# A change to a kernel

A Trainium2 kernel in Tile. Each change is traced through the code before it is run; then its result is given, and at the end why.

## The inputs

From the reference program:

~~~python
D_MODEL = 1024
BATCH = 1
SEQ = 256
DEPTH = 2
CHUNK = 64
D_MIX = D_MODEL
CONV_GROUPS = 8
CONV_GROUP_DIM = 64
W_CONV = CONV_GROUPS * CONV_GROUP_DIM
CONV_K = 3
LRU_HEADS = 8
LRU_HEAD_DIM = 64
W_LRU = LRU_HEADS * LRU_HEAD_DIM
LRU_CONV_K = 4
RG_C = 8.0
D_IN_TOT = 3 * W_CONV + 2 * W_LRU
D_FF = 3584
N_EXPERTS = 8
TOP_K = 2
N_DENSE = (DEPTH + 1) // 2
N_MOE = DEPTH // 2
EPS = 1e-6
kernel_name = "hybrid_shortconv_rglru_moe_trunk"
_drawn_inputs = setup_inputs
def setup_inputs(seed: int = 0) -> dict:
    key = jax.random.key(seed)
    ks = jax.random.split(key, 24)
    f32 = jnp.float32
    nrm = lambda k, shape, fan_in: jax.random.normal(k, shape, f32) * (fan_in ** -0.5)
    u = jax.random.uniform(ks[11], (DEPTH, W_LRU), f32, minval=0.9, maxval=0.999)
    a0 = u ** (1.0 / RG_C)
    lam = jnp.log(a0) - jnp.log1p(-a0)
    return {
        "x": jax.random.normal(ks[0], (BATCH, SEQ, D_MODEL), f32),
        "norm_mix": 1.0 + 0.02 * jax.random.normal(ks[1], (DEPTH, D_MODEL), f32),
        "norm_ffn": 1.0 + 0.02 * jax.random.normal(ks[2], (DEPTH, D_MODEL), f32),
        "norm_final": 1.0 + 0.02 * jax.random.normal(ks[3], (D_MODEL,), f32),
        "w_in": nrm(ks[4], (DEPTH, D_MODEL, D_IN_TOT), D_MODEL),
        "conv_w": nrm(ks[5], (DEPTH, CONV_K, W_CONV), CONV_K),
        "lru_conv_w": nrm(ks[6], (DEPTH, LRU_CONV_K, W_LRU), LRU_CONV_K),
        "lru_conv_b": 0.02 * jax.random.normal(ks[7], (DEPTH, W_LRU), f32),
        "lru_wa": nrm(ks[8], (DEPTH, LRU_HEADS, LRU_HEAD_DIM, LRU_HEAD_DIM), LRU_HEAD_DIM),
        "lru_ba": 0.02 * jax.random.normal(ks[9], (DEPTH, W_LRU), f32),
        "lru_wx": nrm(ks[10], (DEPTH, LRU_HEADS, LRU_HEAD_DIM, LRU_HEAD_DIM), LRU_HEAD_DIM),
        "lru_bx": 0.02 * jax.random.normal(ks[12], (DEPTH, W_LRU), f32),
        "lru_lambda": lam,
        "w_out": nrm(ks[13], (DEPTH, D_MIX, D_MODEL), D_MIX),
        "ffn_w_gate": nrm(ks[14], (N_DENSE, D_MODEL, D_FF), D_MODEL),
        "ffn_w_up": nrm(ks[15], (N_DENSE, D_MODEL, D_FF), D_MODEL),
        "ffn_w_down": nrm(ks[16], (N_DENSE, D_FF, D_MODEL), D_FF),
        "w_router": nrm(ks[17], (N_MOE, D_MODEL, N_EXPERTS), D_MODEL),
        "moe_w_gate": nrm(ks[18], (N_MOE, N_EXPERTS, D_MODEL, D_FF), D_MODEL),
        "moe_w_up": nrm(ks[19], (N_MOE, N_EXPERTS, D_MODEL, D_FF), D_MODEL),
        "moe_w_down": nrm(ks[20], (N_MOE, N_EXPERTS, D_FF, D_MODEL), D_FF),
    }
def setup_inputs(seed=0):
    import zlib
    import numpy as np
    out = dict(_drawn_inputs(seed))
    spreads = {}
    factors = {'norm_final': 8.996, 'lru_ba': 26.99, 'lru_bx': 8.0}
    for name, (base, spread) in spreads.items():
        noise = np.random.default_rng([zlib.crc32(name.encode()), seed]).standard_normal(out[name].shape)
        drawn = base * np.exp(spread * noise) if base else spread * noise
        out[name] = __import__('jax').numpy.asarray(drawn.astype(out[name].dtype))
    for name, factor in factors.items():
        out[name] = (out[name] * factor).astype(out[name].dtype)
    return out
~~~

## The kernel

This version passes the check below. Parts that the changes do not touch are left out, as marked.

~~~python
from contextlib import ExitStack
import concourse.bass as bass
import concourse.tile as tile
from concourse import mybir
from concourse._compat import with_exitstack
F32 = mybir.dt.float32
F16 = mybir.dt.float16
I32 = mybir.dt.int32
AF = mybir.ActivationFunctionType
OP = mybir.AluOpType
PSUM = bass.MemoryType.PSUM
P = 128
T = 256
D = 1024
KD = D // P
NE = 8
NG = 14
CAP = 80
EPS = 1e-6
SX = 16.0
SY = 4.0
SW = 256.0
IN_SCALE = 1.0 / (SX * SW)
OUT_SCALE = 1.0 / (SY * SW)
RAW = 11
PAIRS = 5
SPLIT = 9
MOE = 28 + 3 * NG
SPARE = (("gw", "ig"), ("a", "th"), ("cs", "r"))
LEAD = (7.0, 3.0)
FIRST_SPARE = MOE + 9 + RAW
TOGETHER = FIRST_SPARE + len(SPARE)
_SMALL = {}
_n = 0
for _name, _w in (("nm", 16), ("nf", 16), ("nl", 8), ("cw", 24), ("lw", 32), ("lb", 8), ("ba", 8),
                  ("bx", 8), ("lam", 8), ("wr", 64)):
    _SMALL[_name] = (_n, _n + _w)
    _n += _w
NSMALL = _n
NORMS = 40
@with_exitstack
def trunk(ctx: ExitStack, tc: tile.TileContext, x, w, we, small, gates, last, out):
    nc = tc.nc
    V, S, PE, G = nc.vector, nc.scalar, nc.tensor, nc.gpsimd
    const = ctx.enter_context(tc.tile_pool(name="const", bufs=1))
    rawp = ctx.enter_context(tc.tile_pool(name="rawp", bufs=PAIRS))
    spl = ctx.enter_context(tc.tile_pool(name="spl", bufs=SPLIT))
    wk = ctx.enter_context(tc.tile_pool(name="wk", bufs=1))
    pp = ctx.enter_context(tc.tile_pool(name="pp", bufs=4, space=PSUM))
    def t4(n, shape=(P, 4, T), dt=F32, **kw):
        return wk.tile(list(shape), dt, name=n, tag=n, **kw)
    def mm(shape=(P, 2, T), dt=F32):
        return pp.tile(list(shape), dt, name="mm", tag="mm", bufs=4)
    def acc(shape=(P, 2, T), dt=F32):
        return pp.tile(list(shape), dt, name="acc", tag="acc", bufs=4)
    xT = t4("xT", (P, KD, T))
    for k in range(0, KD, 2):
        nc.sync.dma_start(xT[:, k:k + 2], x[:, k:k + 2])
    sm = const.tile([P, NSMALL], F32, name="sm")
    nc.sync.dma_start(sm[:, :NORMS], small[:, :NORMS])
    par = {n: sm[:, a:b] for n, (a, b) in _SMALL.items()}
    raw, parts = {}, {}
    state = {"loaded": 0, "split": 0, "experts": False}
    NT = MOE + 3 * NG * NE
    def load(upto):
        while state["loaded"] < min(upto, NT, NT if state["experts"] else FIRST_SPARE):
            i = state["loaded"]
            at = i - FIRST_SPARE
            if 0 <= at < len(SPARE):
                raw[i] = [(slice(j * 1024, (j + 1) * 1024), t4(n, (P, 1024))) for j, n in enumerate(SPARE[at])]
            else:
                t = space(i)
                raw[i] = [(sl, t[:, sl]) for sl in pieces(i)]
            if i >= TOGETHER and i + 1 < NT - 2:
                raw[i + 1] = [(slice(0, 2048), space(i + 1))]
                nc.sync.dma_start(state["pair"], we[(i - MOE + 1) // 2].rearrange("p h c -> p (h c)"))
                state["loaded"] += 2
                continue
            for sl, t in raw[i]:
                nc.sync.dma_start(t, (w[i] if i < MOE else we[(i - MOE + 1) // 2][:, (i - MOE + 1) % 2])[:, sl])
            state["loaded"] += 1
    def space(i):
        if i == MOE + 18:
            return state["half"][:, :2048]
        if i == MOE + 19:
            return t4("extra", (P, 2048))
        k = (i + (i >= TOGETHER)) % 2
        if k == 0:
            state["pair"] = rawp.tile([P, 4096], F32, name="raw")
        if i == MOE + 4:
            state["half"] = state["pair"]
        return state["pair"][:, k * 2048:(k + 1) * 2048]
    def pieces(i):
        n = 2 if i in (0, NT - 2, NT - 1) else 1
        return [slice(j * 2048 // n, (j + 1) * 2048 // n) for j in range(n)]
    def split_pieces(r, t, step=2048):
        for sl, src in r:
            n = sl.stop - sl.start
            for k in range(0, n, step):
                to = slice(sl.start + k, sl.start + min(k + step, n))
                yield t[:, 0, to], t[:, 1, to], src[:, k:min(k + step, n)]
    def heads(r, t, step=2048):
        for hi, _, src in split_pieces(r, t, step):
            S.activation(hi, src, AF.Copy, scale=SW)
    def tails(r, t, step=2048):
        for hi, lo, src in split_pieces(r, t, step):
            V.scalar_tensor_tensor(lo, src, SW, hi, op0=OP.mult, op1=OP.subtract)
    def split_tile(i, r):
        t = spl.tile([P, 2, 2048], F16, name="hl")
        for piece in split_pieces(r, t):
            hi, lo, src = piece
            S.activation(hi, src, AF.Copy, scale=SW)
            V.scalar_tensor_tensor(lo, src, SW, hi, op0=OP.mult, op1=OP.subtract)
        parts[i] = [t[:, 0], t[:, 1]]
    def whole(i):
        return i >= MOE and ((i - MOE) % 6 == 5 or i == FIRST_SPARE)
    def split(upto):
        while state["split"] < min(upto, NT):
            i = state["split"]
            load(i + 1)
            if whole(i):
                parts[i] = [t[:, k:k + D] for _, t in raw.pop(i) for k in range(0, t.shape[1], D)]
            else:
                split_tile(i, raw.pop(i))
            state["split"] += 1
            load(i + 1 + RAW)
    def gate_weights(l):
        t = t4("gw", (P, 2, 4, P))
        nc.sync.dma_start(t, gates[:, l])
        return t
    load(3)
    nc.sync.dma_start(sm[:, NORMS:], small[:, NORMS:])
    load(4)
    gw = {0: gate_weights(0)}
    load(RAW)
    jp = const.tile([P, P], I32, name="jp")
    G.iota(jp, pattern=[[1, P]], base=0, channel_multiplier=-1)
    identf = const.tile([P, P], F32, name="identf")
    V.tensor_scalar(identf, jp, 0.0, None, op0=OP.is_equal)
    onesf = const.tile([P, 1], F32, name="onesf")
    V.memset(onesf, 1.0)
    early = const.tile([P, 1], F32, name="early")
    S.activation(early, onesf, AF.Sqrt)
    nsp = const.tile([P, 8], F32, name="nsp")
    psp = const.tile([P, 8], F32, name="psp")
    lws = const.tile([P, 32], F32, name="lws")
    wrg = const.tile([P, KD, NE], F32, name="wrg")
    def constants():
        lam = par["lam"]
        lt = const.tile([P, 6, 8], F32, name="lt")
# ... lines 151 to 169 left out
    def squares(ssq, sqs):
        V.tensor_tensor(sqs[0], sqs[0], sqs[1], op=OP.add)
        V.tensor_tensor(sqs[0][:, 0:2], sqs[0][:, 0:2], sqs[0][:, 2:4], op=OP.add)
        V.tensor_tensor(ssq, sqs[0][:, 0], sqs[0][:, 1], op=OP.add)
    def rows(sqs):
        ms = acc((P, 2))
        for n, sq in enumerate(sqs):
            for c in range(2):
                PE.matmul(ms[:, c:c + 1], sq[:, c * P:(c + 1) * P], onesf, start=(n == 0 and c == 0),
                          stop=(n == len(sqs) - 1), skip_group_check=True)
        sd = wk.tile([P, 2], F32, name="sd", bufs=2)
        r = wk.tile([P, 2], F32, name="rn", bufs=2)
        V.tensor_scalar(sd, ms, 1.0 / (D * SX * SX), EPS / (SX * SX), op0=OP.mult, op1=OP.add)
        S.activation(sd, sd, AF.Sqrt)
        V.reciprocal(r, sd)
        return r, sd
    def spread(cols, o):
        for c in range(2):
            PE.transpose(o[:, c * P:(c + 1) * P], cols[:, c:c + 1].to_broadcast([P, P]), identf)
    def limited(sd):
        sdl = wk.tile([P, 2], F32, name="sdl", bufs=2)
        rl = wk.tile([P, 2], F32, name="rl", bufs=2)
        V.tensor_scalar(sdl, sd, 1.0 / (8.0 * SX), None, op0=OP.max)
        V.reciprocal(rl, sdl)
        o = mm((P, T))
        spread(rl, o)
        rs = wk.tile([P, T], F32, name="rs", bufs=2)
        S.activation(rs, o, AF.Copy)
        nrm["rs"], nrm["sdl"] = rs, sdl
    def chunk(h, k, gcol, scale):
        xs = wk.tile([P, T], F32, name="xs", bufs=2)
        V.scalar_tensor_tensor(xs, xT[:, k], gcol[:, k:k + 1], scale, op0=OP.mult, op1=OP.mult)
        S.activation(h[:, 0, k], xs, AF.Copy)
        V.tensor_tensor(h[:, 1, k], xs, h[:, 0, k], op=OP.subtract)
    def first_norm(gcol):
        sqs = [t4("uc"), t4("ge")]
        for k in range(KD):
            S.activation(sqs[k // 4][:, k % 4], xT[:, k], AF.Square)
            if k % 2:
                V.tensor_tensor(sqs[k // 4][:, k % 4], sqs[k // 4][:, k % 4 - 1], sqs[k // 4][:, k % 4], op=OP.add)
# ... lines 210 to 217 left out
    def residual(accs, gcol):
# ... lines 219 to 225 left out
        def sums():
            ssq = wk.tile([P, T], F32, name="ssq")
            squares(ssq, sqs)
            r, sd = rows([ssq])
            q = wk.tile([P, 2], F32, name="q", bufs=2)
            V.scalar_tensor_tensor(q, r, IN_SCALE, nrm["sdl"], op0=OP.mult, op1=OP.mult)
            got["q"], got["sd"] = q, sd
        def finish():
            o = acc((P, T))
            spread(got["q"], o)
            nrm["rr"] = wk.tile([P, T], F32, name="rr", bufs=2)
            S.activation(nrm["rr"], o, AF.Copy)
            return got["sd"]
        return h, sums, finish
    def both(row):
        return row[:, None, :].to_broadcast([P, 2, T])
    def mm3(o, wt, cols, a_hi, a_lo, start, stop):
        PE.matmul(o, wt[0][:, cols], a_hi, start=start, stop=False, skip_group_check=True)
        PE.matmul(o, wt[0][:, cols], a_lo, start=False, stop=False, skip_group_check=True)
        PE.matmul(o, wt[1][:, cols], a_hi, start=False, stop=stop, skip_group_check=True)
    pos = {"t": 0}
    def take(n=1):
        i = pos["t"]
        pos["t"] += n
        return list(range(i, i + n))
    def proj(h, look):
        (i,) = take()
        split(i + 1)
        wt = parts.pop(i)
        o = mm()
        for k in range(KD):
            for c in range(2):
                mm3(o[:, c], wt, slice(k * 256 + c * P, k * 256 + (c + 1) * P), h[:, 0, k], h[:, 1, k],
                    start=(k == 0 and c == 0), stop=(k == KD - 1))
        split(i + 1 + look)
        return o
    def mixer(l, h, sums, finish, later):
# ... lines 263 to 296 left out
        if rr is not None:
            rr2 = wk.tile([P, T], F32, name="rr2")
            V.tensor_tensor(rr2, rr, rr, op=OP.mult)
        cs = t4("cs")
        def c_gate(s):
            o = proj(h, 2)
            sl = slice(2 * s, 2 * s + 2)
            if rr is not None:
                V.tensor_tensor(cs[:, sl], o, both(rr2), op=OP.mult)
            else:
                S.activation(cs[:, sl], o, AF.Copy, scale=IN_SCALE * IN_SCALE)
# ... lines 308 to 330 left out
        yb = wk.tile([P, 2, 4, T], F16, name="yb", tag="ge")
# ... lines 332 to 347 left out
        yc = wk.tile([P, 2, 4, T], F16, name="yc", tag="cs")
# ... lines 349 to 356 left out
        for n, kk in enumerate((4, 6, 0, 2)):
# ... lines 358 to 363 left out
            for q, d in order:
                y, k = (yb, kk + q - 4) if kk >= 4 else (yc, kk + q)
                mm3(accs[d // 2][:, d % 2], wt, slice(q * D + d * P, q * D + (d + 1) * P), y[:, 0, k], y[:, 1, k],
                    start=(n == 0 and q == 0 and d % 2 == 0), stop=(n == 3 and q == 1))
            split(i + 3)
        return accs
    def gate_up(ig, iu, h, n, between=None):
        if isinstance(iu, int) and iu < MOE:
            split(iu + 1)
        wts = [parts.pop(ig), parts.pop(iu)]
        if 4 * n <= 512:
            banks = [mm((P, 2, 2, n))]
            o = [[banks[0][:, a, c] for c in range(2)] for a in range(2)]
            first = {(0, 0)}
        else:
            banks = [mm((P, 2, n)) for _ in range(2)]
            o = [[banks[c][:, a] for c in range(2)] for a in range(2)]
            first = {(0, 0), (0, 1)}
        for a in range(2):
            for k in range(KD):
                for c in range(2):
                    mm3(o[a][c], wts[a], slice(k * 256 + c * P, k * 256 + (c + 1) * P), h(0, k), h(1, k),
                        start=(k == 0 and (a, c) in first), stop=(k == KD - 1))
            if a == 0 and between is not None:
                between()
        return banks
    def hidden(banks, n, hd, rr=None, tags=("ssq", "rr2")):
        for b, bank in enumerate(banks):
            if rr is not None:
                gu = wk.tile([P, 2, T], F32, name="gu", tag=("uc", "ge")[b])
                V.tensor_tensor(gu, bank, both(rr), op=OP.mult)
                bank, scale, sg, hf = gu, 1.0, gu[:, 0], gu[:, 1]
            else:
                shape = list(bank.shape[:1]) + list(bank.shape[2:])
                scale = IN_SCALE
                sg, hf = [wk.tile(shape, F32, name=f"sg{i}", tag=t) for i, t in enumerate(tags)]
            S.activation(sg, bank[:, 0], AF.Silu, scale=scale)
            if hd.dtype == F32:
                V.scalar_tensor_tensor(hd, bank[:, 1], scale * SY * SW, sg, op0=OP.mult, op1=OP.mult)
                continue
            V.scalar_tensor_tensor(hf, bank[:, 1], scale * SY, sg, op0=OP.mult, op1=OP.mult)
            sl = slice(0, 2) if len(banks) == 1 else b
            S.activation(hd[:, 0, sl], hf, AF.Copy)
            V.tensor_tensor(hd[:, 1, sl], hf, hd[:, 0, sl], op=OP.subtract)
        return hd
    def ffn(l, h, sums, finish, later):
        hh = lambda part, k: h[:, part, k]
        accs = []
        def down(g, i, hd):
            split(i + 1)
            wt = parts.pop(i)
            if g == 0:
                accs.extend(acc() for _ in range(4))
            order = [(c, d) for c in range(2) for d in range(KD)]
            if g == NG - 1:
                order = [(c, d) for d in range(KD) for c in range(2)]
            for c, d in order:
                mm3(accs[d // 2][:, d % 2], wt, slice(c * D + d * P, c * D + (d + 1) * P), hd[:, 0, c], hd[:, 1, c],
                    start=(g == 0 and c == 0 and d % 2 == 0), stop=(g == NG - 1 and c == 1))
        def space(g):
            return wk.tile([P, 2, 2, T], F16, name="hd", tag=("cs", "a", "th")[g % 3])
        waiting = []
        for g in range(NG):
            ig, iu, idn = take(3)
            banks = gate_up(ig, iu, hh, T, finish if g == 1 else None)
            split(idn + 1 + 3)
            if g == 0:
                sums()
                held = (banks, idn)
                continue
            if g == 1:
                waiting.append((0, held[1], hidden(held[0], T, space(0), nrm["rr"])))
                later()
            hd = hidden(banks, T, space(g), nrm["rr"])
            waiting.append((g, idn, hd))
            if 0 < g < NG - 1:
                down(*waiting.pop(0))
        while waiting:
            down(*waiting.pop(0))
        return accs
    def moe(l, accs, extra_load):
        base = pos["t"]
        state["experts"] = True
        split(MOE + 8)
        load(FIRST_SPARE + len(SPARE))
        gcol = par["nf"][:, l * 8:(l + 1) * 8]
        B = lambda n, *s, dt=F32: wk.tile([P, *s], dt, name=n)
        half = D // 2
        def yts(c, q):
            return xT[:, 4 * q + c:4 * q + c + 3:2]
        hg = wk.tile([P, 2, 2, D], F16, name="hg", tag="h")
        lg, slot, sel = B("lg", 2, NE), B("slot", 2, NE), B("sel", 2, NE, dt=F16)
        rS = B("rS", 2)
        def another(i, step):
            t = spl.tile([P, 2, 2048], F16, name="hl")
            parts[i] = [t[:, 0], t[:, 1]]
            return list(split_pieces(raw.pop(i), t, step))
        def head(piece):
            S.activation(piece[0], piece[2], AF.Copy, scale=SW)
        def tail(piece):
            V.scalar_tensor_tensor(piece[1], piece[2], SW, piece[0], op0=OP.mult, op1=OP.subtract)
        def routing():
            for piece in another(MOE + 8, 1024):
                head(piece)
                tail(piece)
            ninth = another(MOE + 9, 1024)
            logit = mm((P, 2, NE))
            ssq = wk.tile([P, T], F32, name="ssq")
            xg = [t4("uc"), t4("ge")]
            sqs = {}
            def residual_chunk(d):
                V.scalar_tensor_tensor(xT[:, d], accs[d // 2][:, d % 2], OUT_SCALE, xT[:, d], op0=OP.mult, op1=OP.add)
                for c in range(2):
                    PE.matmul(logit[:, c], xT[:, d, c * P:(c + 1) * P], wrg[:, d], start=(d == 0 and c == 0),
                              stop=(d == KD - 1), skip_group_check=True)
            def square(d):
                sqs[d] = ssq if d == 0 else wk.tile([P, T], F32, name="sq", tag=("xs", "rs", "rr")[d % 3], bufs=2)
                S.activation(sqs[d], xT[:, d], AF.Square)
            def weighted(a, b):
                for d in range(a, b):
                    S.activation(xg[d // 4][:, d % 4], xT[:, d], AF.Copy, scale=gcol[:, d:d + 1])
            def add(d):
                V.tensor_tensor(ssq, ssq, sqs[d], op=OP.add)
            for p in range(4):
                for d in (2 * p, 2 * p + 1):
                    residual_chunk(d)
                for d in (2 * p, 2 * p + 1):
                    square(d)
                for d in (2 * p - 2, 2 * p - 1):
                    if d > 0:
                        add(d)
                if p < 2:
                    weighted(2 * p, 2 * p + 2)
            weighted(4, 8)
            for d in (6, 7):
                add(d)
            above, same = B("above", 2, NE, NE), B("same", 2, NE, NE)
            rk, sd = B("rk", 2, NE), wk.tile([P, 2], F32, name="sd", bufs=2)
            ms = acc((P, 2))
            for c in range(2):
                PE.matmul(ms[:, c:c + 1], ssq[:, c * P:(c + 1) * P], onesf, start=(c == 0), stop=True,
                          skip_group_check=True)
            V.tensor_copy(lg, logit)
# ... lines 507 to 518 left out
            def turn(q, c):
                tr = turned[q, c] = (acc if (q, c) == (1, 1) else mm)((P, half))
                for z in range(4):
                    PE.transpose(tr[:, z * P:(z + 1) * P], xg[q][:, z, c * P:(c + 1) * P], identf)
                S.activation(hg[:, c, 0, q * half:(q + 1) * half], tr, AF.Copy, scale=rS[:, c:c + 1])
            def rest(q, c):
                sl = slice(q * half, (q + 1) * half)
                V.scalar_tensor_tensor(hg[:, c, 1, sl], turned[q, c], rS[:, c:c + 1], hg[:, c, 0, sl], op0=OP.mult,
                                       op1=OP.subtract)
# ... lines 528 to 538 left out
            for q in range(2):
                gather_products(0, q)
                gather_parts(0, q)
            for c in range(2):
                rest(1, c)
            for q in range(2, 4):
                gather_products(0, q)
                gather_parts(0, q)
            for piece in ninth:
                head(piece)
                tail(piece)
            S.activation(B("warm", 1), identf[:, 0:1], AF.Silu)
            load(MOE + 10 + RAW + len(SPARE))
        lists, got, hes = {}, {}, {}
        def gather_lists(e):
            lists[e] = wk.tile([P, 2, CAP], F16, name="oh", tag="rs", bufs=2)
            for c in range(2):
                V.tensor_scalar(lists[e][:, c], iota1, slot[:, c, e:e + 1], None, op0=OP.is_equal)
            hes[e] = wk.tile([P, KD, 2, CAP], F16, name="he", tag=("uc", "ge")[e % 2])
        def gather_products(e, q):
            o = got[e, q] = mm((P, 2, 2, CAP))
            for z in range(2):
                k = 2 * q + z
                for part in range(2):
                    for c in range(2):
                        PE.matmul(o[:, z, part], hg[:, c, part, k * P:(k + 1) * P], lists[e][:, c],
                                  start=(z == 0 and part == 0 and c == 0), stop=(c == 1), skip_group_check=True)
        def gather_parts(e, q):
            S.activation(hes[e][:, 2 * q:2 * q + 2], got.pop((e, q)), AF.Copy)
        comb = B("comb", 2, NE)
        def softmax():
            mx, ex, sv = B("mx", 2), B("ex", 2, NE), B("sv", 2)
            V.tensor_reduce(mx, lg, axis=mybir.AxisListType.X, op=OP.max)
            V.tensor_tensor(ex, lg, mx[:, :, None].to_broadcast([P, 2, NE]), op=OP.subtract)
            for c in range(2):
                V.tensor_scalar(ex[:, c], ex[:, c], rS[:, c:c + 1], 1.0 / SX, op0=OP.mult, op1=OP.mult)
            S.activation(ex, ex, AF.Exp)
            V.tensor_tensor(ex, ex, sel, op=OP.mult)
            V.tensor_reduce(sv, ex, axis=mybir.AxisListType.X, op=OP.add)
            V.reciprocal(sv, sv)
            V.tensor_scalar(sv, sv, 1.0 / SY, None, op0=OP.mult)
            V.tensor_tensor(comb, ex, sv[:, :, None].to_broadcast([P, 2, NE]), op=OP.mult)
        most, mx1, mxi, each = B("most", NE), B("mx1", 1), B("mxi", 1, dt=I32), B("each", NE, dt=I32)
        def lengths():
            total = mm((P, NE))
            for c in range(2):
                PE.matmul(total, onesq, sel[:, c], start=(c == 0), stop=(c == 1))
            V.tensor_copy(most, total)
            V.tensor_reduce(mx1, most, axis=mybir.AxisListType.X, op=OP.max)
            V.tensor_copy(mxi, mx1)
            V.tensor_copy(each, most)
        def turn_back(q):
            o = mm((P, 2, T))
            for c in range(2):
                for z in range(2):
                    PE.transpose(o[:, c, z * P:(z + 1) * P], xT[:, 2 * q + z, c * P:(c + 1) * P], identf)
            S.activation(xT[:, 2 * q:2 * q + 2], o, AF.Copy)
        sgt, back = {}, {}
        def scatter_turn(e):
            back[e] = mm((CAP, T))
            for c in range(2):
                PE.matmul(back[e][:, c * P:(c + 1) * P], lists[e][:, c], identh, start=(c == 0), stop=(c == 1),
                          skip_group_check=True)
        def scatter_copy(e):
            sgt[e] = wk.tile([CAP, T], F16, name="sgt", tag="rr", bufs=2)
            S.activation(sgt[e], back.pop(e), AF.Copy)
        steps = [(e, g) for e in range(NE) for g in range(NG)]
        eaccs = {}
        def down(e, g, i, hd):
            wt = parts.pop(i)
            if g == 0:
                eaccs[e] = [acc((CAP, half)) for _ in range(2)]
            if whole(i):
                for c in range(2):
                    for q in range(2):
                        PE.matmul(eaccs[e][q], hd[:, c], wt[c][:, q * half:(q + 1) * half], start=(g == 0 and c == 0),
                                  stop=(g == NG - 1 and c == 1), skip_group_check=True)
                return
            for c in range(2):
                for part, wpart in ((0, 0), (0, 1), (1, 0)):
                    for q in range(2):
                        PE.matmul(eaccs[e][q], hd[:, part, c], wt[wpart][:, c * D + q * half:c * D + (q + 1) * half],
                                  start=(g == 0 and c == 0 and part == 0 and wpart == 0),
                                  stop=(g == NG - 1 and c == 1 and part == 1), skip_group_check=True)
        def evacuate(e):
            ye = wk.tile([CAP, 2, D], F16, name="ye", tag="r")
            for q in range(2):
                sl = slice(q * half, (q + 1) * half)
                S.activation(ye[:, 0, sl], eaccs[e][q], AF.Copy, scale=OUT_SCALE * SY)
                V.scalar_tensor_tensor(ye[:, 1, sl], eaccs[e][q], OUT_SCALE * SY, ye[:, 0, sl], op0=OP.mult,
                                       op1=OP.subtract)
            return ye
        def combine(e, ye, c=None):
            for c in range(2) if c is None else (c,):
                for q in range(2):
                    o = mm((P, half))
                    for part in range(2):
                        PE.matmul(o, sgt[e][:, c * P:(c + 1) * P], ye[:, part, q * half:(q + 1) * half],
                                  start=(part == 0), stop=(part == 1))
                    V.scalar_tensor_tensor(yts(c, q), o.rearrange("p (n t) -> p n t", n=2), comb[:, c, e:e + 1],
                                           yts(c, q), op0=OP.mult, op1=OP.add)
        todo = {"heads": MOE + 10, "tails": MOE + 10, "n": 9}
        halves = {}
        def next_heads():
            while todo["heads"] < NT and whole(todo["heads"]):
                i = todo["heads"]
                parts[i] = [t[:, k:k + D] for _, t in raw.pop(i) for k in range(0, t.shape[1], D)]
                todo["heads"] += 1
            i = todo["heads"]
            if i == NT:
                return
            todo["heads"] += 1
            t = spl.tile([P, 2, 2048], F16, name="hl")
            halves[i] = (raw.pop(i), t)
            heads(*halves[i])
            parts[i] = [t[:, 0], t[:, 1]]
        def next_tails():
            while todo["tails"] < NT and whole(todo["tails"]):
                todo["tails"] += 1
            i = todo["tails"]
            if i == NT:
                return
            todo["tails"] += 1
            todo["n"] += 1
            tails(*halves.pop(i))
            load(i + 1 + RAW + len(SPARE))
        def groups():
            ready = None
            for n, (e, g) in enumerate(steps):
                ig, iu, idn = take(3)
                he = hes[e]
                bank = gate_up(ig, iu, lambda part, k: he[:, k, part], CAP)[0]
                if ready is not None and n > 1:
                    combine(*ready, c=(g - 1))
                    if g == 2:
                        ready = None
                if g == 4:
                    scatter_turn(e)
                if n == 10:
                    lengths()
                if e == 0 and 10 <= g < 14:
                    turn_back(g - 10)
                if 8 <= g < 12 and e + 1 < NE:
                    gather_products(e + 1, g - 8)
                if n:
                    down(*before)
                used = sum(not whole(i) for i in range(MOE, iu + 1))
                lead = LEAD[0] + (LEAD[1] - LEAD[0]) * n / (len(steps) - 1)
                k = max(1 if n == 0 else 0, used + int(lead) - todo["n"])
                sg, hf = [wk.tile([P, 2, CAP], F32, name=f"sg{j}", tag=t) for j, t in enumerate(("ssq", "rr2"))]
                hd = wk.tile([P, 2, CAP] if whole(idn) else [P, 2, 2, CAP], F32 if whole(idn) else F16, name="hdm",
                             tag="xs", bufs=2)
                for j in range(k + 2):
                    if j < k:
                        next_heads()
                    if j == 0:
                        S.activation(sg, bank[:, 0], AF.Silu, scale=IN_SCALE)
                    if j < k:
                        next_tails()
                    if j == 0:
                        V.scalar_tensor_tensor(hd if whole(idn) else hf, bank[:, 1],
                                               IN_SCALE * SY * (SW if whole(idn) else 1.0), sg, op0=OP.mult,
                                               op1=OP.mult)
                    if j == 1 and not whole(idn):
                        S.activation(hd[:, 0], hf, AF.Copy)
                        V.tensor_tensor(hd[:, 1], hf, hd[:, 0], op=OP.subtract)
                if n and before[1] == NG - 1:
                    ready = (before[0], evacuate(before[0]))
                if g == 4:
                    scatter_copy(e)
                if n == 12:
                    softmax()
                if g == 7 and e + 1 < NE:
                    gather_lists(e + 1)
                if 8 <= g < 12 and e + 1 < NE:
                    gather_parts(e + 1, g - 8)
                if n == 13:
                    counts["longest"] = nc.values_load(mxi[0:1, 0:1], min_val=0, max_val=T)
                if e == NE - 1 and g == 0:
                    extra_load()
                before = (e, g, idn, hd)
            return before
        counts = {}
# ... lines 722 to 725 left out
        with tc.If(longest > CAP):
# ... lines 727 to 729 left out
            h = spl.tile([P, 2, KD, T], F16, name="hall", tag="hl")
            for c in range(2):
                for k in range(KD):
                    o = mm((P, 2, P))
                    for part in range(2):
                        PE.matmul(o[:, part], hg[:, c, part, k * P:(k + 1) * P], identh, start=(part == 0),
                                  stop=(part == 1), skip_group_check=True)
                    S.activation(h[:, :, k, c * P:(c + 1) * P], o, AF.Copy)
            hh = lambda part, k: h[:, part, k]
            def all_tokens(e):
                banks = gate_up(("spill", 0), ("spill", 1), hh, T)
                hd = hidden(banks, T, wk.tile([P, 2, 2, T], F16, name="hds", tag="gw"), tags=("uc", "ge"))
                wt = parts.pop(("spill", 2))
                for c in range(2):
                    for q in range(2):
                        o = mm((P, half))
                        for z in range(2):
                            for n, (part, wpart) in enumerate(((0, 0), (0, 1), (1, 0))):
                                PE.matmul(o, hd[:, part, z, c * P:(c + 1) * P],
                                          wt[wpart][:, z * D + q * half:z * D + (q + 1) * half],
                                          start=(z == 0 and n == 0), stop=(z == 1 and n == 2))
                        V.scalar_tensor_tensor(yts(c, q), o.rearrange("p (n t) -> p n t", n=2), over[:, c, e:e + 1],
                                               yts(c, q), op0=OP.mult, op1=OP.add)
            for e in range(NE):
                count = nc.values_load(each[0:1, e:e + 1], min_val=0, max_val=T)
                with tc.If(count > CAP):
                    with tc.For_i(0, NG // 2, 1) as pair:
                        for n in range(6):
                            r = rawp.tile([P, 4096], F32, name="raw")
                            at = pair * 3 + (e * NG * 3 // 2 + (n + 1) // 2)
                            nc.sync.dma_start(r[:, :2048], we[bass.ds(at, 1), :, (n + 1) % 2].rearrange("o p c -> (o p) c"))
                            split_tile(("spill", n % 3), [(slice(0, 2048), r[:, :2048])])
                            if n % 3 == 2:
                                all_tokens(e)
        ready = B("ready", 1)
        S.activation(ready, xT[:, 0, 0:1], AF.Square)
        S.activation(ready, ready, AF.Sqrt)
        down(*before)
        combine(NE - 1, evacuate(NE - 1))
        return yts
    def routing_constants():
        V.tensor_scalar(upto, jp, 0.0, None, op0=OP.is_ge)
        V.memset(onesq, 1.0)
        V.tensor_scalar(identh, jp, 0.0, None, op0=OP.is_equal)
        G.iota(earlier, pattern=[[1, NE], [-1, NE]], base=0, channel_multiplier=0, allow_small_or_imprecise_dtypes=True)
        V.tensor_scalar(earlier, earlier, 0.0, None, op0=OP.is_gt)
        G.iota(iota1, pattern=[[1, CAP]], base=1, channel_multiplier=0, allow_small_or_imprecise_dtypes=True)
    upto = const.tile([P, P], F16, name="upto")
    onesq = const.tile([P, P], F16, name="onesq")
    identh = const.tile([P, P], F16, name="identh")
    earlier = const.tile([P, NE, NE], F32, name="earlier")
    iota1 = const.tile([P, CAP], F32, name="iota1")
    late = {}
    def gl_load():
        late["gl"] = t4("cs", (P, D))
        nc.sync.dma_start(late["gl"], last.partition_broadcast(P))
    nm, nf = par["nm"], par["nf"]
    h, sd = first_norm(nm[:, 0:8])
    V.tensor_scalar(lws, par["lw"], IN_SCALE, None, op0=OP.mult)
    def later0(sd):
        constants()
        limited(sd)
    accs = mixer(0, h, None, lambda: sd, later0)
    h, sums, finish = residual(accs, nf[:, 0:8])
    def later1():
        routing_constants()
        limited(nrm["sd1"])
    def finish1():
        nrm["sd1"] = finish()
    gw[1] = gate_weights(1)
# ... lines 800 to 803 left out
    gl = late["gl"]
    half = D // 2
    fs = wk.tile([P, 2, 2], F32, name="fs")
    fr = wk.tile([P, 2], F32, name="fr")
    for c in range(2):
        for q in range(2):
            junk = t4(("a", "th")[q], (P, half))
            S.activation(junk.rearrange("p (n t) -> p n t", n=2), yts(c, q), AF.Square, accum_out=fs[:, c, q:q + 1])
        V.tensor_tensor(fr[:, c:c + 1], fs[:, c, 0:1], fs[:, c, 1:2], op=OP.add)
        V.tensor_scalar(fr[:, c:c + 1], fr[:, c:c + 1], 1.0 / D, EPS, op0=OP.mult, op1=OP.add)
        S.activation(fr[:, c:c + 1], fr[:, c:c + 1], AF.Sqrt)
        V.reciprocal(fr[:, c:c + 1], fr[:, c:c + 1])
        ot = t4(("uc", "ge")[c], (P, D))
        for q in range(2):
            sl = slice(q * half, (q + 1) * half)
            V.tensor_tensor(ot[:, sl].rearrange("p (n t) -> p n t", n=2), yts(c, q),
                            gl[:, sl].rearrange("p (n t) -> p n t", n=2), op=OP.mult)
        for q in range(2):
            sl = slice(q * half, (q + 1) * half)
            if q == 0:
                S.activation(ot[:, sl], ot[:, sl], AF.Copy, scale=fr[:, c:c + 1])
            else:
                V.tensor_scalar(ot[:, sl], ot[:, sl], fr[:, c:c + 1], None, op0=OP.mult)
            nc.sync.dma_start(out[c * P:(c + 1) * P, sl], ot[:, sl])
def _stream(np, inputs):
    f = lambda n: np.ascontiguousarray(inputs[n], dtype=None)
    w_in, w_out = f("w_in"), f("w_out")
    tiles = []
    def mix(l):
        a = w_in[l].reshape(KD, P, 5, 2, 256)[:, :, [3, 4, 0, 2, 1]]
        tiles.append(a.transpose(2, 3, 1, 0, 4).reshape(10, P, 2048))
        b = w_out[l].reshape(4, 2, P, D)[[2, 3, 0, 1]]
        tiles.append(b.transpose(0, 2, 1, 3).reshape(4, P, 2048))
    def swiglu(to, wg, wu, wd):
        n = wg.shape[0]
        a = [m.reshape(n, KD, P, NG, 256).transpose(0, 3, 2, 1, 4).reshape(n, NG, 1, P, 2048) for m in (wg, wu)]
        a.append(wd.reshape(n, NG, 2, P, D).transpose(0, 1, 3, 2, 4).reshape(n, NG, 1, P, 2048))
        to.append(np.concatenate(a, axis=2).reshape(n * NG * 3, P, 2048))
    mix(0)
    swiglu(tiles, f("ffn_w_gate"), f("ffn_w_up"), f("ffn_w_down"))
# ... lines 844 to 848 left out
    return np.concatenate(tiles, axis=0), experts.reshape(-1, 2, P, 2048).transpose(0, 2, 1, 3)
# ... lines 850 to 864 left out
    w, we = _stream(np, inputs)
    return {"x": x, "w": w, "we": we, "small": small, "gates": gates, "last": a("norm_final")}
def kernel(**inputs):
# ... lines 868 to 872 left out
    for name, v in _layout(np, inputs).items():
        v = np.ascontiguousarray(v)
        arrays[f"in_{name}"] = v
        args.append(nc.dram_tensor(f"in_{name}", v.shape, mybir.dt.from_np(v.dtype), kind="ExternalInput").ap())
    args.append(nc.dram_tensor("out_0", (T, D), F32, kind="ExternalOutput").ap())
# ... lines 878 to 882 left out
~~~

## The check

Each version is built for the chip and then run in the instruction-level simulator with its race detector on. The run must end, and the outputs must be finite and agree with the reference within bounds. A version can fail by a data race, a semaphore race, a deadlock, NaN or inf, wrong values, a read of memory that it has not written, or a refusal by the build. The simulator fills memory that was never written with NaN and refuses most reads of bytes that still belong to an earlier tile. Tile gives a tile its slot at its first write; tiles of one tag take their slots in the order in which the code first writes them, while other ready work may be reordered; a deadlock over slots is found when the kernel is built.

## Change 1, to the kernel above

~~~diff
--- before.py
+++ after.py
@@ -29,7 +29,7 @@
 SPARE = (("gw", "ig"), ("a", "th"), ("cs", "r"))
 LEAD = (7.0, 3.0)
 FIRST_SPARE = MOE + 9 + RAW
-TOGETHER = FIRST_SPARE + len(SPARE)
+TOGETHER = MOE + 59
 _SMALL = {}
 _n = 0
 for _name, _w in (("nm", 16), ("nf", 16), ("nl", 8), ("cw", 24), ("lw", 32), ("lb", 8), ("ba", 8),
@@ -43,7 +43,6 @@
     nc = tc.nc
     V, S, PE, G = nc.vector, nc.scalar, nc.tensor, nc.gpsimd
     const = ctx.enter_context(tc.tile_pool(name="const", bufs=1))
-    rawp = ctx.enter_context(tc.tile_pool(name="rawp", bufs=PAIRS))
     spl = ctx.enter_context(tc.tile_pool(name="spl", bufs=SPLIT))
     wk = ctx.enter_context(tc.tile_pool(name="wk", bufs=1))
     pp = ctx.enter_context(tc.tile_pool(name="pp", bufs=4, space=PSUM))
@@ -62,34 +61,53 @@
     raw, parts = {}, {}
     state = {"loaded": 0, "split": 0, "experts": False}
     NT = MOE + 3 * NG * NE
+    spaces = [(t, h) for t in [wk.tile([P, 4096], F32, name=f"raw{j}") for j in range(PAIRS)] for h in range(2)]
+    spaces.append((wk.tile([P, 2048], F32, name="raw"), 0))
+    taken = {}
+    def space(i):
+        mate = taken.get(i - 1)
+        better = [s for s in spaces if mate and s[0] is mate[0]] if (i - MOE) % 2 == 0 else             [(t, h) for t, h in spaces if (t, 1 - h) in spaces]
+        t, h = taken[i] = (better or spaces)[0]
+        spaces.remove((t, h))
+        return t[:, h * 2048:(h + 1) * 2048]
+    def pairs():
+        return [t for t, h in spaces if h == 0 and (t, 1) in spaces]
+    def release(i):
+        if i in taken:
+            spaces.append(taken.pop(i))
+    def load_spare():
+        for at, names in enumerate(SPARE):
+            i = FIRST_SPARE + at
+            raw[i] = [(slice(j * 1024, (j + 1) * 1024), t4(n, (P, 1024))) for j, n in enumerate(names)]
+            for sl, t in raw[i]:
+                nc.sync.dma_start(t, source(i)[:, sl])
+    def source(i):
+        return w[i] if i < MOE else we[(i - MOE + 1) // 2][:, (i - MOE + 1) % 2]
     def load(upto):
         while state["loaded"] < min(upto, NT, NT if state["experts"] else FIRST_SPARE):
             i = state["loaded"]
-            at = i - FIRST_SPARE
-            if 0 <= at < len(SPARE):
-                raw[i] = [(slice(j * 1024, (j + 1) * 1024), t4(n, (P, 1024))) for j, n in enumerate(SPARE[at])]
+            if i == FIRST_SPARE:
+                state["loaded"] += len(SPARE)
+                continue
+            if i >= TOGETHER and (i - MOE) % 2 and i + 1 < NT - 2 and (pairs() or len(raw) > 3):
+                if not pairs():
+                    return
+                t = pairs()[0]
+                for h in range(2):
+                    taken[i + h] = (t, h)
+                    spaces.remove((t, h))
+                    raw[i + h] = [(slice(0, 2048), t[:, h * 2048:(h + 1) * 2048])]
+                nc.sync.dma_start(t, we[(i - MOE + 1) // 2].rearrange("p h c -> p (h c)"))
+                state["loaded"] += 2
+                continue
+            elif not spaces:
+                return
             else:
                 t = space(i)
                 raw[i] = [(sl, t[:, sl]) for sl in pieces(i)]
-            if i >= TOGETHER and i + 1 < NT - 2:
-                raw[i + 1] = [(slice(0, 2048), space(i + 1))]
-                nc.sync.dma_start(state["pair"], we[(i - MOE + 1) // 2].rearrange("p h c -> p (h c)"))
-                state["loaded"] += 2
-                continue
             for sl, t in raw[i]:
-                nc.sync.dma_start(t, (w[i] if i < MOE else we[(i - MOE + 1) // 2][:, (i - MOE + 1) % 2])[:, sl])
+                nc.sync.dma_start(t, source(i)[:, sl])
             state["loaded"] += 1
-    def space(i):
-        if i == MOE + 18:
-            return state["half"][:, :2048]
-        if i == MOE + 19:
-            return t4("extra", (P, 2048))
-        k = (i + (i >= TOGETHER)) % 2
-        if k == 0:
-            state["pair"] = rawp.tile([P, 4096], F32, name="raw")
-        if i == MOE + 4:
-            state["half"] = state["pair"]
-        return state["pair"][:, k * 2048:(k + 1) * 2048]
     def pieces(i):
         n = 2 if i in (0, NT - 2, NT - 1) else 1
         return [slice(j * 2048 // n, (j + 1) * 2048 // n) for j in range(n)]
@@ -122,6 +140,7 @@
                 parts[i] = [t[:, k:k + D] for _, t in raw.pop(i) for k in range(0, t.shape[1], D)]
             else:
                 split_tile(i, raw.pop(i))
+                release(i)
             state["split"] += 1
             load(i + 1 + RAW)
     def gate_weights(l):
@@ -442,10 +461,10 @@
             down(*waiting.pop(0))
         return accs
     def moe(l, accs, extra_load):
-        base = pos["t"]
         state["experts"] = True
         split(MOE + 8)
-        load(FIRST_SPARE + len(SPARE))
+        load(NT)
+        load_spare()
         gcol = par["nf"][:, l * 8:(l + 1) * 8]
         B = lambda n, *s, dt=F32: wk.tile([P, *s], dt, name=n)
         half = D // 2
@@ -466,6 +485,7 @@
             for piece in another(MOE + 8, 1024):
                 head(piece)
                 tail(piece)
+            release(MOE + 8)
             ninth = another(MOE + 9, 1024)
             logit = mm((P, 2, NE))
             ssq = wk.tile([P, T], F32, name="ssq")
@@ -481,7 +501,7 @@
                 S.activation(sqs[d], xT[:, d], AF.Square)
             def weighted(a, b):
                 for d in range(a, b):
-                    S.activation(xg[d // 4][:, d % 4], xT[:, d], AF.Copy, scale=gcol[:, d:d + 1])
+                    G.tensor_scalar(xg[d // 4][:, d % 4], xT[:, d], gcol[:, d:d + 1], None, op0=OP.mult)
             def add(d):
                 V.tensor_tensor(ssq, ssq, sqs[d], op=OP.add)
             for p in range(4):
@@ -492,9 +512,9 @@
                 for d in (2 * p - 2, 2 * p - 1):
                     if d > 0:
                         add(d)
-                if p < 2:
-                    weighted(2 * p, 2 * p + 2)
-            weighted(4, 8)
+                weighted(2 * p, 2 * p + 2)
+                if p > 1:
+                    head(ninth[p - 2])
             for d in (6, 7):
                 add(d)
             above, same = B("above", 2, NE, NE), B("same", 2, NE, NE)
@@ -545,10 +565,10 @@
                 gather_products(0, q)
                 gather_parts(0, q)
             for piece in ninth:
-                head(piece)
                 tail(piece)
+            release(MOE + 9)
             S.activation(B("warm", 1), identf[:, 0:1], AF.Silu)
-            load(MOE + 10 + RAW + len(SPARE))
+            load(NT)
         lists, got, hes = {}, {}, {}
         def gather_lists(e):
             lists[e] = wk.tile([P, 2, CAP], F16, name="oh", tag="rs", bufs=2)
@@ -605,6 +625,11 @@
         steps = [(e, g) for e in range(NE) for g in range(NG)]
         eaccs = {}
         def down(e, g, i, hd):
+            products(e, g, i, hd)
+            if whole(i):
+                release(i)
+                load(NT)
+        def products(e, g, i, hd):
             wt = parts.pop(i)
             if g == 0:
                 eaccs[e] = [acc((CAP, half)) for _ in range(2)]
@@ -661,7 +686,8 @@
             todo["tails"] += 1
             todo["n"] += 1
             tails(*halves.pop(i))
-            load(i + 1 + RAW + len(SPARE))
+            release(i)
+            load(NT)
         def groups():
             ready = None
             for n, (e, g) in enumerate(steps):
@@ -688,17 +714,28 @@
                 sg, hf = [wk.tile([P, 2, CAP], F32, name=f"sg{j}", tag=t) for j, t in enumerate(("ssq", "rr2"))]
                 hd = wk.tile([P, 2, CAP] if whole(idn) else [P, 2, 2, CAP], F32 if whole(idn) else F16, name="hdm",
                              tag="xs", bufs=2)
+                if n == 0:
+                    tenth = another(todo["heads"], 1024)
+                    for piece in tenth:
+                        head(piece)
                 for j in range(k + 2):
-                    if j < k:
+                    if j < k and n:
                         next_heads()
                     if j == 0:
                         S.activation(sg, bank[:, 0], AF.Silu, scale=IN_SCALE)
-                    if j < k:
+                    if j < k and n:
                         next_tails()
+                    elif j < k:
+                        tail(tenth[0])
                     if j == 0:
                         V.scalar_tensor_tensor(hd if whole(idn) else hf, bank[:, 1],
                                                IN_SCALE * SY * (SW if whole(idn) else 1.0), sg, op0=OP.mult,
                                                op1=OP.mult)
+                    if j == 0 and n == 0:
+                        tail(tenth[1])
+                        release(todo["tails"])
+                        todo.update(heads=todo["heads"] + 1, tails=todo["tails"] + 1, n=todo["n"] + 1)
+                        load(NT)
                     if j == 1 and not whole(idn):
                         S.activation(hd[:, 0], hf, AF.Copy)
                         V.tensor_tensor(hd[:, 1], hf, hd[:, 0], op=OP.subtract)
@@ -750,15 +787,16 @@
                                           start=(z == 0 and n == 0), stop=(z == 1 and n == 2))
                         V.scalar_tensor_tensor(yts(c, q), o.rearrange("p (n t) -> p n t", n=2), over[:, c, e:e + 1],
                                                yts(c, q), op0=OP.mult, op1=OP.add)
+            spill = [t[:, h * 2048:(h + 1) * 2048] for t, h in spaces[:3]]
             for e in range(NE):
                 count = nc.values_load(each[0:1, e:e + 1], min_val=0, max_val=T)
                 with tc.If(count > CAP):
                     with tc.For_i(0, NG // 2, 1) as pair:
                         for n in range(6):
-                            r = rawp.tile([P, 4096], F32, name="raw")
+                            r = spill[n % 3]
                             at = pair * 3 + (e * NG * 3 // 2 + (n + 1) // 2)
-                            nc.sync.dma_start(r[:, :2048], we[bass.ds(at, 1), :, (n + 1) % 2].rearrange("o p c -> (o p) c"))
-                            split_tile(("spill", n % 3), [(slice(0, 2048), r[:, :2048])])
+                            nc.sync.dma_start(r, we[bass.ds(at, 1), :, (n + 1) % 2].rearrange("o p c -> (o p) c"))
+                            split_tile(("spill", n % 3), [(slice(0, 2048), r)])
                             if n % 3 == 2:
                                 all_tokens(e)
         ready = B("ready", 1)
~~~

### Trace

**Step 1. The hunks.**
- `TOGETHER` moves from MOE+14+9=MOE+23 to MOE+59, which only alters when double-width DMAs begin.
- The pool `rawp` goes. Five `wk` tiles `raw0..raw4` of [P,4096] and one `raw` of [P,2048] replace it, listed as half-slots in `spaces`, with `taken`, `release`, `pairs`.
- `load` allocates from `spaces`; `load_spare` fills the SPARE tiles separately; `state["half"]` and the tag `extra` vanish.
- `split` releases a raw slot after `split_tile`.
- `moe` drops `base`, calls `load(NT)` and `load_spare()`.
- `routing`: `weighted` goes from ScalarE to GpSimd, and the ninth tile's heads move earlier.
- `down` wraps `products` and releases whole tiles.
- `groups` treats tile MOE+10 by halves at n=0.
- The spill path uses three free half-slots.

**Step 2. Space and names.** Before: 5×16 KiB in `rawp` plus 8 KiB for `extra`, 88 KiB. After: 5×16 KiB plus 8 KiB for `raw`, 88 KiB. The sum per partition is unchanged. Each tile has its own name, as the helper `B` does in the same pool, so the five do not share one slot. No printed line still names `rawp`, `half`, `pair` or `base`; some of `routing` and lines 722-729 are left out, so that is as far as the print shows.

**Step 3. First loads, by hand.** MOE=70, FIRST_SPARE=90, NT=406. `load(11)`: i=0 has no mate, so `better` is empty and `spaces[0]`=(raw0,0) goes. i=1 is odd, takes the first full pair, (raw1,0); i=2 takes its mate (raw1,1). 3..8 fill raw2, raw3, raw4. i=9 finds no pair and takes (raw0,1). i=10 finds no mate free and takes (raw,0). Eleven slots, eleven loads. `split` of 0 emits head and tail, then `release(0)`, then `load(12)` loads 11 into raw0's first half. The DMA comes after the readers in code, and both touch the same tile, so the tracked write-after-read orders it. Closed for the dense phase, where no index below 70 is whole.

**Step 4. Entering `moe`.** The last dense group calls `split(idn+4)`, idn=69, so 70..72 are split and loads reach 83. `split(78)` continues: 73 and 74 release, `loaded`=86. Index 75 is whole ((75-70)%6=5), so it keeps its slot and `load(87)` returns at `elif not spaces`. 76 frees a slot and 86 is loaded; 77 frees one and 87 is loaded. Held: 75, 78..87, eleven. `load(NT)` returns. `load_spare` fills `raw[90..92]` on tags gw, ig, a, th, cs, r.
Do 88 and 89 get lost? `loaded` stays 88, so they are loaded later. Do the spare DMAs, now ahead of 88 and 89, wait on something behind them? Their tags' earlier tiles are mixer and dense FFN tiles, whose weights are already split. No cycle.

**Step 5. Routing's ninth tile.** `another(MOE+9, 1024)` gives two pieces of 1024, as raw[79] is one 2048 piece. `if p > 1: head(ninth[p - 2])` uses 0 and 1, and the final loop emits tails only, so every head precedes its tail. Does tag `hl` have a slot this early? Live are 70,71,72,73,74,76,77,78, eight; 79 is the ninth and needs the slot of dense tile 69. That is read by the last dense `down`, which residual_chunk(6) and (7) wait for anyway and which needs nothing of this head. No cycle.
`release(MOE+8)` and `release(MOE+9)` follow their tails; `load(NT)` then loads 88 and 89, skips 90..92, and stops at 93.

**Step 6. `G.tensor_scalar`.** Operands are xg, xT and `gcol`, all F32 in SBUF; the Trainium skill's bar on GpSimd concerns PSUM only. The scalar is [P,1], the product the same as Copy with scale. xT[:, d] was written by VectorE in `residual_chunk(d)` of the same p, and the PE transposes in `turn` read xg afterwards; Tile puts semaphores across engines. All eight chunks are covered, 2p and 2p+1 for p=0..3. The first writes still go uc, then ge. The shared DVE port can only delay.

**Step 7. n=0 in `groups`.** used=2, lead 7, n=9, so k=max(1,0)=1. `tenth` is tile 80, not whole. Its `hl` slot is that of 70, read by the `gate_up` already emitted. Heads for both pieces come first. At j=0 `tail(tenth[0])` runs through the `elif`, then the hidden product, then `tail(tenth[1])`, `release(80)`, and the counters become 81, 81, 10. `load(NT)` puts 93 in 80's slot. `another` set `parts[80]`. At j=1 and 2 nothing tails twice, since k=1.
n=1: used=5, int(6.96)=6, k=1. `next_heads` passes whole 81 as views and heads 82; tails skip 81, release 82, load 94.

**Step 8. Whole tiles.** Could a whole slot be overwritten before use? `next_tails` skips whole indices without `release`; only `down` releases, after `products(e, g, i, hd)` has emitted its matmuls. For 75 that is at n=2. Tile 90 lives in spare tags, and `if i in taken` makes its release empty.

**Step 9. Does `raw.pop` ever miss?** Before 129 `load` stops only with no slot left: of eleven slots the few wholes ahead of use hold about three, so several raw tiles remain. From 129, an odd offset without a pair returns only if `len(raw) > 3`. `next_heads` pops at most two, then `next_tails` releases and loads again; at three or fewer a single load proceeds. No empty pop.
Pair indices: 129 gives we row 30, halves 0 and 1 being 129 and 130, matching `source`. Last: 401 pairs with 402; 403 fails 404<404 and loads singly; 404 and 405 load in two pieces each, and whole 405's two 1024 pieces give wt[0], wt[1].

**Step 10. Spill path.** After `groups`, only 405 is still taken, so `spaces[:3]` are three free halves and `down(*before)` still finds 405. The DMA writes r in full before `split_tile` reads it, and reuse at n=3..5 is tracked on the same tile. `r` is already 2048 wide, as the slice was.

**Step 11. Weighing.** The riskiest new access is a load into a reused half-slot. `release(i)` comes after the last reader in each of its places, so dependence tracking on a persistent tile orders it. The weakest remaining spots are unseen uses of dropped names and GpSimd's acceptance of the scalar form. No fault follows from the printed lines; the forecast is a pass.

Verdict before the run: it passes the check (chance of passing: 88 in 100).

### Result

The version passed the check. It also gave the right result on a Trainium2 chip.

## Why change 1 passed

A near version deadlocked:

~~~text
DeadlockException: Deadlock detected!
Tile raw0_75 (needed by I-87, InstDMACopy from kernel.py::109) is waiting for a slot of tag 'raw0' (without tag= or offset=, a tile's tag is its name) of pool 'wk' (bufs=1); all of that tag's slots are held by raw0_74.
Tile raw1_77 (needed by I-90, InstDMACopy from kernel.py::109) is waiting for a slot of tag 'raw1' (without tag= or offset=, a tile's tag is its name) of pool 'wk' (bufs=1); all of that tag's slots are held by raw1_76.
Tile raw2_79 (needed by I-94, InstDMACopy from kernel.py::109) is waiting for a slot of tag 'raw2' (without tag= or offset=, a tile's tag is its name) of pool 'wk' (bufs=1); all of that tag's slots are held by raw2_78.
[cut]
~~~

From that version to this one:

~~~diff
--- before.py
+++ after.py
@@ -62,5 +62,5 @@
     state = {"loaded": 0, "split": 0, "experts": False}
     NT = MOE + 3 * NG * NE
-    spaces = [(wk.tile([P, 4096], F32, name=f"raw{j}"), h) for j in range(PAIRS) for h in range(2)]
+    spaces = [(t, h) for t in [wk.tile([P, 4096], F32, name=f"raw{j}") for j in range(PAIRS)] for h in range(2)]
     spaces.append((wk.tile([P, 2048], F32, name="raw"), 0))
     taken = {}
~~~

The place most easily broken is the list of half-slots. Code and message together give the rule: each `wk.tile` call makes a new tile. Without `tag=` or `offset=`, a tile's tag is its name, and with `wk`'s `bufs=1` two tiles of one tag compete for one slot.

The passing line runs `wk.tile` in the inner list, once per `j`. Its outer loop then pairs that one tile with `h` 0 and 1, so (raw0,0) and (raw0,1) are halves of the same memory. This also makes `(t, 1 - h) in spaces` and `pairs()` meaningful.

The near version called `wk.tile` inside the loop over `h`, so each name had two tiles. The message shows them: `raw0_75` waits for tag `raw0`, held by `raw0_74`; likewise `raw1_77` behind `raw1_76` and `raw2_79` behind `raw2_78`. By the code, no mate would ever match there, so load 0 would take the first `raw0` tile and load 1 the second. `release(i)` only returns a Python entry to `spaces`; it frees no Tile slot. The first tile goes back into `spaces` for later loads, so it likely stays live behind work that needs the second. The exact cycle is inferred, since the message is cut.

In the passing version, reuse of a half is an ordinary dependence on a persistent tile: the new DMA comes after the readers in code.

The trace in hindsight. Step 2 decided slot sharing on "Each tile has its own name". That is true here and is just what fails in the near version, where ten tiles share five names; the step did not show that it rests on one `wk.tile` call per `j`. Its "No printed line still names `rawp`, `half`, `pair` or `base`" is false as worded: `half = D // 2`, the spill loop's `pair` and the `base=` arguments remain, and only the dropped uses are gone.

Step 4 is false: "idn=69, so 70..72 are split and loads reach 83". Mixer 0 takes 0..13 and the dense FFN 14..55, so its last idn is 55. Tile 69 is likely the second mixer's last output tile (left-out lines); by then `split(i + 3)` has split 70 and 71 and loaded through 82. The end state, 75 and 78..87 held, still recounts to eleven.

Step 5 repeats it: "the slot of dense tile 69" and "the last dense `down`".

The result settles the doubts about dropped names and the `G.tensor_scalar` form.

To carry over. When a change replaces rotating tiles by persistent ones cut into halves, count the `tile()` calls per tag (without `tag=` or `offset=`, the name): with `bufs=1`, two halves under one tag must come from one call, because a second call with that tag is a second tile waiting for the same slot.
